# A change to a kernel

A Trainium2 kernel in raw Bass. Each change is traced through the code before it is run; then its result is given, and at the end why.

## The inputs

From the reference program:

~~~python
D_MODEL = 1024
BATCH = 1
SEQ = 512
DEPTH = 1
RET_HEADS = 4
RET_DK = 128
RET_DV = 256
RET_CHUNK = 128
ROPE_BASE = 10000.0
ATT_PATTERNS = ((128, 1), (512, 4), (2048, 16))
ATT_GROUPS = 3
ATT_HEADS_PER_GROUP = 4
ATT_HEADS = ATT_GROUPS * ATT_HEADS_PER_GROUP
ATT_DH = 128
ATT_QBLOCK = 128
REL_BUCKETS = 32
REL_MAX_EXACT = REL_BUCKETS // 2
REL_MAX_DIST = 2048
N_EXPERTS = 32
TOP_K = 4
D_EXPERT = D_MODEL
SWIGLU_LIMIT = 7.0
SWIGLU_ALPHA = 1.702
MOE_BLOCK = 128
EPS = 1e-6
GN_EPS = 1e-5
RET_QK_W = RET_HEADS * RET_DK
RET_V_W = RET_HEADS * RET_DV
ATT_W = ATT_HEADS * ATT_DH
ATT_OUT_W = ATT_HEADS_PER_GROUP * ATT_DH
IN_SPLITS = (RET_QK_W, RET_QK_W, RET_V_W, RET_V_W, ATT_W, ATT_W, ATT_W, D_MODEL, D_MODEL)
IN_W = 9728
MIX_WIDTH = D_MODEL
DA_HEADS = 4
DA_QK_DIM = 64
DA_V_DIM = 2 * DA_QK_DIM
DA_WIDTH = DA_HEADS * DA_V_DIM
GLA_HEADS = 4
GLA_V_DIM = 64
GLA_K_DIM = GLA_V_DIM // 2
GLA_WIDTH = GLA_HEADS * GLA_V_DIM
GLA_GATE_RANK = 16
GLA_GATE_NORM = 16.0
def setup_inputs(seed=0):
    out = dict(first_inputs(seed))
    for name, value in second_inputs(seed + 1).items():
        if name != "x":
            out[name + "_2"] = value
    for name, value in third_inputs(seed + 2).items():
        if name != "x":
            out[name + "_3"] = value
    return out
def setup_inputs(seed=0):
    import zlib
    import numpy as np
    out = dict(_drawn_inputs(seed))
    spreads = {}
    factors = {'b_mlp1': 5.074,
     'b_mlp2': 5.02,
     'rwkv_k_k_3': 6.966,
     'rwkv_ln_w_3': 8.0,
     'rwkv_ln_b_3': 8.0,
     'norm_final_3': 2.692}
    for name, (base, spread) in spreads.items():
        noise = np.random.default_rng([zlib.crc32(name.encode()), seed]).standard_normal(out[name].shape)
        drawn = base * np.exp(spread * noise) if base else spread * noise
        out[name] = jnp.asarray(drawn.astype(out[name].dtype))
    for name, factor in factors.items():
        out[name] = (out[name] * factor).astype(out[name].dtype)
    return out
~~~

## The kernel

This version passes the check below. Parts that the changes do not touch are left out, as marked.

~~~python
import math
from contextlib import ExitStack, contextmanager
from dataclasses import dataclass
from typing import Callable
import numpy as np
import concourse.bass as bass
from concourse import mybir
F32 = mybir.dt.float32
F32R = mybir.dt.float32r
I32 = mybir.dt.int32
ALU = mybir.AluOpType
ACT = mybir.ActivationFunctionType
# ... lines 13 to 15 left out
S = 512
NT = S // P
KD = D // P
# ... lines 19 to 26 left out
SPILLS = S * TOPK // CAP - 1
# ... lines 28 to 30 left out
SPLIT = ("ret", "gate_a", "ret_o", "att", "gate_b", "w_o", "b2_qkv", "b2_rest", "b2_out", "b2_up", "b2_down",
# ... lines 32 to 34 left out
        self.chunks, self.stages, self.span, self.slot_loads, self.landed_at = [], [], {}, [0] * RING, []
# ... lines 36 to 38 left out
        self.span[stage] = (first, n + 1)
# ... lines 40 to 54 left out
class Kit:
    def __init__(self, nc, ctx, A, out, stream):
        self.nc, self.ctx, self.A, self.out, self.stream, self.scoped = nc, ctx, A, out, stream, []
# ... lines 58 to 60 left out
        self.hT = self.sb(ctx, "hT", [P, KD, S])
        self.ident = self.sb(ctx, "identity", [P, P])
        self.ones = self.sb(ctx, "ones", [P, P])
        self.ps = ctx.enter_context(nc.psum_tensor("psum", [P, 8, 512], F32))
        self.landed = [self.sem(f"slot{i}_landed") for i in range(RING)]
        self.w = self.sb(ctx, "split_w", [P, 2, 2, HALF], F32R)
        self.rounded, self.split, self.first_used = self.sem("rounded"), self.sem("split"), self.sem("first_used")
        split = [n for n, stage in enumerate(stream.stages) if stage in SPLIT]
        self.split_no = {n: i for i, n in enumerate(split)}
# ... lines 70 to 72 left out
        self.act_evac, self.act_evac_n = self.sem("act_evac"), 0
        self.dve_evac, self.dve_evac_n = self.sem("dve_evac"), 0
# ... lines 75 to 81 left out
    def joined(self):
        with self.nc.Block() as self.block:
            yield
        self.block = None
# ... lines 86 to 92 left out
    def sb(self, ctx, name, shape, dt=F32):
        return ctx.enter_context(self.nc.sbuf_tensor(name, shape, dt))
    def gap(self, ctx, name, nbytes, side="left"):
        ctx.enter_context(self.nc.sbuf_tensor(f"{name}_gap", [P, nbytes // 4], F32, side=side))
# ... lines 97 to 127 left out
    def dve_link(self, ins):
        self.dve_order_n += 1
        ins.then_inc(self.dve_order, 1)
        self.nc.vector.wait_ge(self.dve_order, self.dve_order_n)
# ... lines 132 to 157 left out
def linear(K, stage, kind, src, per_unit, act=None, dve=None, act_runs_ahead=2):
# ... lines 159 to 163 left out
    flight = 8 // banks
    freed, freed0 = (K.dve_evac, K.dve_evac_n) if dve else (K.act_evac, K.act_evac_n)
    act0, dve0 = K.act_evac_n, K.dve_evac_n
# ... lines 167 to 225 left out
        self.K, self.nc = K, K.nc
# ... lines 227 to 263 left out
        self.first, self.kind, self.pair, self.norm = K.stream.span[stage][0], kind, pair, norm
# ... lines 265 to 274 left out
        K, nc = self.K, self.nc
# ... lines 276 to 296 left out
        self.first, self.pair = K.stream.span[stage][0], pair
# ... lines 298 to 305 left out
        K, n = self.K, self.first
# ... lines 307 to 316 left out
class SourceAhead(SplitAhead):
# ... lines 318 to 337 left out
    def products(self, pe):
        K, n, x = self.K, self.first, self.part_of(0)
        pe.wait_ge(K.split, self.number(n, 0))
# ... lines 341 to 348 left out
class SplitWeights(SplitAhead):
    def __init__(self, K, stage, last=None):
# ... lines 351 to 371 left out
    def ready(self, pe, n, place):
        pe.wait_ge(self.K.split, self.number(n, place))
        width = self.K.stream.chunks[n][0][0]
        return self.K.w[:, place, :, :].rearrange("p s (k n) -> p s k n", n=width)
    def used(self, ins, place):
# ... lines 377 to 384 left out
    def tiles(self, pe, n, pair, out, count=2):
# ... lines 386 to 421 left out
def linear_split(K, stage, kind, src, per_unit, act=None, dve=None, act_runs_ahead=2, paired=True, tiles=None,
# ... lines 423 to 429 left out
    flight = 8 // banks
    assert not tiles or units <= flight
    freed, freed0 = (K.dve_evac, K.dve_evac_n) if dve else (K.act_evac, K.act_evac_n)
    act0, dve0 = K.act_evac_n, K.dve_evac_n
# ... lines 434 to 436 left out
    with ExitStack() as ctx:
# ... lines 438 to 533 left out
                onward.low(po, KD - 2)
        def tensor(pe):
# ... lines 536 to 548 stand in the diff
                out = unit_banks(j)
                if j == 1:
# ... lines 551 to 603 left out
        def scalar(sc, follow=None):
            if lead:
                lead.scalar(sc, begin)
            def take(j):
                sc.wait_ge(K.chunk_used, first + (j + 1) * per_unit)
                if dve and j >= act_runs_ahead:
                    sc.wait_ge(K.dve_evac, dve0 + j - act_runs_ahead + 1)
                act(j, unit_banks(j)).then_inc(K.act_evac, 1)
# ... lines 612 to 616 left out
        def vector(ve, follow=None):
            if lead:
                lead.vector(ve, begin)
            def take(j):
                if act:
                    ve.wait_ge(K.act_evac, act0 + j + 1)
# ... lines 623 to 631 left out
                dve(j, unit_banks(j)).then_inc(K.dve_evac, 1)
# ... lines 633 to 653 left out
    if hold:
        return Stage(sync, pool, tensor, scalar, vector,
                     lambda eng, rows: eng.wait_ge(K.dve_evac, dve0 + (rows + 1) // 2),
                     lambda pe, j: pe.wait_ge(K.dve_evac, dve0 + units - 1 + j))
class Columns:
    def __init__(self, K, name, vectors, ctx, cols=None):
        self.K, self.vectors, self.at, r = K, vectors, {}, 0
# ... lines 661 to 667 left out
        self.loaded, self.turned, self.copied = (K.sem(f"{name}_{s}") for s in ("loaded", "turned", "copied"))
# ... lines 669 to 673 left out
        K, r = self.K, self.n
# ... lines 675 to 679 left out
class Norm:
    def __init__(self, K, name, ctx, scale, shift, dst=None, pair=None, xn=None, junk=None):
        self.K, self.nc, self.scale, self.shift, self.dst, self.pair = K, K.nc, scale, shift, dst, pair
        self.name, n_ = name, lambda s: K.sem(f"{name}_{s}")
        self.x_ready, self.squared, self.summed, self.var, self.root = (
            n_(s) for s in ("x_ready", "squared", "summed", "var", "root"))
        self.inverted, self.normed, self.turned, self.high = (n_(s) for s in ("inverted", "normed", "turned", "high"))
# ... lines 687 to 703 left out
    def act_tiles(self, sc):
# ... lines 705 to 710 left out
        def root(t):
            sc.wait_ge(self.var, t + 1)
            nc.scalar.activation(self.sd[:, t:t + 1], ss[:, 0, t:t + 1], ACT.Sqrt, scale=1.0 / D).then_inc(self.root, 1)
        def scale(t):
# ... lines 715 to 790 left out
        bias = self.shift[:, k:k + 1] if self.shift is not None else 0.0
        return self.nc.scalar.activation(out, self.K.ps[:, k, :], ACT.Identity, scale=self.scale[:, k:k + 1], bias=bias)
    def act_evac(self, sc):
# ... lines 794 to 807 left out
    def dve_evac(self, ve):
# ... lines 809 to 832 left out
class Modulation:
    def __init__(self, K, stage, ctx, c_cols, bias_cols, bias, gates, mods, gains, vector, sections, chunk, part_banks,
                 total_banks):
        self.K, self.nc, self.c, self.bias_cols, self.bias = K, K.nc, c_cols, bias_cols, bias
        self.gates, self.mods, self.gains, self.sections, self.chunk = gates, mods, gains, sections, chunk
        self.part_banks, self.total_banks = part_banks, total_banks
        n_ = lambda s: K.sem(f"{stage}_{s}")
        self.sig_done, self.cs_done, self.evac, self.loaded = n_("sig"), n_("cs"), n_("evac"), n_("loaded")
        self.copied, self.summed, self.mods_ready = n_("copied"), n_("summed"), n_("mods_ready")
# ... lines 842 to 857 left out
    def act_begin(self, sc):
        self.nc.scalar.activation(self.cv, self.c, ACT.Sigmoid).then_inc(self.sig_done, 1)
    def dve_constants(self, ve):
        K, nc = self.K, self.nc
# ... lines 862 to 874 left out
        K, ahead = self.K, len(self.part_banks)
# ... lines 876 to 898 left out
        K, nc, out, s = self.K, self.nc, self.total(i), self.sections[i]
# ... lines 900 to 910 left out
    def dve_mods(self, ve, i):
        nc, sec = self.nc, 3 * i
        bias = lambda sec: self.bias_cols[:, KD * (2 * i + sec % 3):KD * (2 * i + sec % 3) + KD]
        self.K.dve_link(nc.vector.tensor_tensor(self.mods[:, 2 * i + 1, :], self.cols[:, sec, :], bias(sec), ALU.add))
        self.K.dve_link(nc.vector.tensor_tensor(self.cols[:, sec + 1, :], self.cols[:, sec + 1, :], bias(sec + 1), ALU.add))
        nc.vector.scalar_tensor_tensor(self.mods[:, 2 * i, :], self.cols[:, sec + 1, :], 1.0, self.gains[i], ALU.add,
                                       ALU.mult).then_inc(self.mods_ready, 1)
# ... lines 918 to 922 left out
def enter(K, C, M, norm, onward):
# ... lines 924 to 926 left out
    with K.stage() as block:
# ... lines 928 to 937 left out
        def _(sc):
            C.sp(sc)
            sc.wait_ge(C.copied, 1)
            M.act_begin(sc)
# ... lines 942 to 948 left out
            sc.wait_ge(M.mods_ready, 1)
# ... lines 950 to 955 stand in the diff
        def _(pe):
# ... lines 957 to 968 left out
        def _(ve):
# ... lines 970 to 978 left out
            ve.wait_ge(M.mods_ready, 1)
# ... lines 980 to 982 left out
        self.K, self.nc, self.gain = K, K.nc, gain
        n_ = lambda s: K.sem(f"{name}_{s}")
# ... lines 985 to 1027 left out
class Turnover:
    def __init__(self, K, bias, lam, M, C3, r, gain, junk):
        self.K, self.nc, self.bias, self.lam, self.M, self.C3 = K, K.nc, bias, lam, M, C3
        self.r, self.gain, self.junk = r, gain, junk
        n_ = lambda s: K.sem(f"turnover_{s}")
# ... lines 1033 to 1040 left out
    def act_step(self, sc, j, i):
        K, nc = self.K, self.nc
        if (j, i) == (0, 2):
# ... lines 1044 to 1052 left out
            nc.scalar.activation(self.sd, self.sums, ACT.Sqrt, scale=1.0 / D).then_inc(self.root, 1)
# ... lines 1054 to 1060 left out
        K, nc, sums = self.K, self.nc, self.sums
# ... lines 1062 to 1083 left out
def enter_turned(K, dst, pair, asked):
    with ExitStack() as ctx:
        N = Norm(K, "b2_norm", ctx, K.mods3[:, 0, :], None, dst, pair, K.x)
        onward = Onward(K, "b2_qkv", "N", pair, N)
        with K.stage() as block:
# ... lines 1089 to 1103 left out
            def _(pe):
                pe.nop().then_inc(N.turned, KD)
                onward.products(pe)
def add_residual(K, stage, src, per_unit, gate=None, norm=None, final=None, guests=(), lead=None, parts=None, loads=None,
                 onward=None, source=None, asked=False, vacated=None, entry=None, made=None):
    nc = K.nc
    tiles, after = K.sem(f"{stage}_tiles"), norm or final
# ... lines 1111 to 1126 left out
    linear_split(K, stage, "N", src, per_unit, dve=dve, paired=False, tiles=tiles, after=after,
                 guests=guests, lead=lead, parts=parts, loads=loads, onward=onward, source=source, asked=asked,
                 vacated=vacated, entry=entry, made=made)
# ... lines 1130 to 1167 left out
def retention(K, pair, retpair, spare, name, rel, hot, jobs):
# ... lines 1169 to 1189 left out
        bias = BiasTables(K, name, ctx, rel, hot, jobs, AG * AH, 2,
                          [K.hT[:, a:a + 3, :].rearrange("p a n -> p (a n)") for a in (5, 2)])
        ps = K.ps
# ... lines 1193 to 1344 left out
    def vacated(pe, j):
        if j == 1:
            pe.wait_ge(low_done, RH)
    return bias, vacated
def sigmoid_gate(K, stage, pair, dst, vacated=None, room=None):
# ... lines 1350 to 1357 left out
        self.K, self.nc, self.rel, self.hot_dram, self.jobs, self.heads = K, K.nc, rel, hot_dram, jobs, heads
        n_ = lambda s: K.sem(f"{name}_{s}")
        self.loaded, self.row_done, self.ready, self.copied, self.stored, self.written, self.spread = (
            n_(s) for s in ("loaded", "row", "ready", "copied", "stored", "written", "spread"))
# ... lines 1362 to 1405 left out
        self.K, self.nc, n_ = K, K.nc, lambda s: K.sem(f"b2_lam_{s}")
# ... lines 1407 to 1421 left out
        K, nc, gq, lv = self.K, self.nc, self.gq, self.lv
# ... lines 1423 to 1431 left out
        K, nc = self.K, self.nc
# ... lines 1433 to 1435 left out
def dilated(K, pair, attT, T0, T12, M, tables, vacated):
# ... lines 1437 to 1440 left out
    proj, scores, softmax, transposed, p_ready, av, norm, o_turned, copied, biased, maxed, v_turned, v_ready = (
        K.sem(f"att_{n}") for n in names)
    scale = float(P) ** -0.5
    ps = K.ps
    with ExitStack() as ctx:
# ... lines 1446 to 1455 left out
        with K.stage() as block:
# ... lines 1457 to 1538 left out
            def _(sc):
# ... lines 1540 to 1546 left out
                for h in range(AH):
# ... lines 1548 to 1568 left out
                    for c in range(4):
                        u = 4 * h + c
                        sc.wait_ge(maxed, u + 1)
                        nc.scalar.activation(s[:, u % 2, :], s[:, u % 2, :], ACT.Exp, bias=nm[:, u % 2:u % 2 + 1],
                                             scale=1.0, accum_out=l[:, u % 2:u % 2 + 1]).then_inc(softmax, 1)
# ... lines 1574 to 1636 left out
        self.K, self.A, self.gates = K, A, gates
# ... lines 1638 to 1645 left out
        K, A = self.K, self.A
# ... lines 1647 to 1671 left out
        K, nc, raw, slots = self.K, self.K.nc, self.b1_raw, self.slots
# ... lines 1673 to 1708 left out
        mask, before = K.sb(ctx, "rt_mask", [P, NT + 2, E]), K.sb(ctx, "rt_before", [P, NT + 1, E])
# ... lines 1710 to 1720 left out
        spread = K.sb(ctx, "rt_spread", [P, 2, SPILLS])
# ... lines 1722 to 1884 left out
        self.K, self.nc, self.B = K, K.nc, bufs
        n_ = lambda s: K.sem(f"moe_{s}")
        self.used, self.high, self.low = n_("used"), n_("high"), n_("low")
        self.picked, self.placed, self.read, self.staged = n_("picked"), n_("placed"), n_("read"), n_("staged")
# ... lines 1889 to 1927 left out
    def dve_pick(self, ve, v, first=False):
# ... lines 1929 to 1938 left out
    def dve_stage(self, ve, v, first=False):
# ... lines 1940 to 1965 left out
    def dve_unit(self, ve, u, ahead=True):
# ... lines 1967 to 2018 left out
    def pool_gather(self, po, v, first=False):
# ... lines 2020 to 2043 left out
    def pool_unit(self, po, u, ahead=True):
# ... lines 2045 to 2053 left out
    def act_unit(self, sc, u, ahead=True):
# ... lines 2055 to 2099 left out
        nc, ps, B = self.nc, self.K.ps, self.B
# ... lines 2101 to 2169 left out
        self.bias = lambda t: K.ps[:, (4, 0, 6, 0)[t]:(4, 0, 6, 0)[t] + 2, :]
# ... lines 2171 to 2181 left out
        self.K, self.nc, self.B, self.X = K, K.nc, X.B, X
        n_ = lambda s: K.sem(f"last_{s}")
# ... lines 2184 to 2190 left out
        K, A = self.K, self.K.A
# ... lines 2192 to 2214 left out
        nc, K = self.nc, self.K
# ... lines 2216 to 2225 left out
        nc, K = self.nc, self.K
# ... lines 2227 to 2259 left out
    after, B, X, y_started = SplitAhead(K, last), mix.B, mix.X, mix.y_started
# ... lines 2261 to 2340 left out
def block1(K):
    nc, A = K.nc, K.A
    with ExitStack() as ctx:
# ... lines 2344 to 2346 left out
        C = Columns(K, "b1_cols", [("c", A["c"][0]), ("g_mix", A["g_mix"][0]), ("g_ffn", A["g_ffn"][0]),
                                   *mod_bias(A["b_ada"][0])], ctx)
        col = lambda key, n: C.cols[:, C.at[key]:C.at[key] + n]
# ... lines 2350 to 2352 left out
        with nc.sbuf_tensor("b1_merged", [P, KD, S], F32) as merged:
# ... lines 2354 to 2356 left out
            with ExitStack() as mid:
# ... lines 2358 to 2371 left out
                with nc.sbuf_tensor("b1_retpair", [P, 2, KD, S], F32R) as retpair:
# ... lines 2373 to 2377 left out
                with nc.sbuf_tensor("b1_attT", [P, AH, S], F32) as attT:
# ... lines 2379 to 2385 left out
                    with nc.sbuf_tensor("b1_gate_b", [P, KD, S], F32) as gb:
# ... lines 2387 to 2395 left out
            K.mods3 = K.later_ctx.enter_context(nc.sbuf_tensor("b3_mods", [P, 4, KD], F32, side="right"))
            with ExitStack() as leave:
                tables = RouteTables(K, routing, leave, A, gates[:, 1, :])
                norm = Norm(K, "b1_norm2", leave, mods[:, 2, :], mods[:, 3, :], K.hT)
                add_residual(K, "w_o", merged, 2, gate=gates[:, 0, :], norm=norm, loads=tables, source=source,
                             vacated=lambda pe, j: pe.wait_ge(K.dve_evac, dve1 + j + 1),
# ... lines 2402 to 2455 left out
DH, DQK, DV = 4, 64, 128
# ... lines 2457 to 2482 left out
def group_norm(K, name, view, groups, width, eps, centre=False):
    nc = K.nc
    var, root = K.sem(f"{name}_var"), K.sem(f"{name}_root")
    with ExitStack() as ctx:
# ... lines 2487 to 2489 left out
        spread = ms[:, :].unsqueeze(2).to_broadcast([P, groups, width])
# ... lines 2491 to 2507 left out
def turn_tiles(K, name, sources, dests, scale=None):
    nc = K.nc
    turned, copied = K.sem(f"{name}_turned"), K.sem(f"{name}_copied")
# ... lines 2511 to 2526 left out
def diff_attention(K, name, qT, kT, v, TB, neg_lam, a_out, ss, M, G):
    nc, ps = K.nc, K.ps
    scores, biased, maxed, softmax, mixed, turned, pT_ready, av, stored = (
# ... lines 2530 to 2533 left out
    with ExitStack() as ctx:
# ... lines 2535 to 2542 left out
        with K.stage() as block:
# ... lines 2544 to 2590 left out
            def _(sc):
                def soften(u):
                    b, n = u % 2, (u % NT + 1) * P
                    sc.wait_ge(maxed, u + 1)
                    for m in range(2):
                        nc.scalar.activation(s[:, b, m, 0:n], s[:, b, m, 0:n], ACT.Exp, bias=nm[:, b, m:m + 1],
                                             scale=1.0, accum_out=l[:, b, m:m + 1]).then_inc(softmax, 1)
# ... lines 2598 to 2650 left out
        self.K = K
# ... lines 2652 to 2658 left out
        K, A = self.K, self.K.A
# ... lines 2660 to 2669 left out
def rest_projections(K, pair, rest, glrT, qk, qkT, gq, r, bias):
    nc, ps = K.nc, K.ps
    first, last = K.stream.span["b2_rest"]
    lr, end = K.stream.span["b2_lr"]
    var, root, squared, normed, turned, copied, lr_copied, row_done, row_copied = (
        K.sem(f"rest_{n}") for n in "var root squared normed turned copied lr row rowcopied".split())
    act0, groups = K.act_evac_n, 2 * NT * 8
    with ExitStack() as ctx:
# ... lines 2678 to 2683 left out
        with K.stage() as block:
# ... lines 2685 to 2723 left out
            def _(sc):
                def evacuate(j):
# ... lines 2726 to 2730 left out
                    for t in range(NT):
                        ins = nc.scalar.activation(rest[:, j, t, :], ps[:, 4 * (j % 2) + t, 0:256], ACT.Copy,
                                                   scale=r[:, 1, t:t + 1])
# ... lines 2734 to 2743 left out
                for i in range(2 * DH):
                    sc.wait_ge(turned, i + 1)
                    nc.scalar.activation(qkT[:, i // DH, i % DH, :], ps[:, turn_bank[i], :], ACT.Identity,
                                         scale=gq if i < DH else 1.0, bias=0.0).then_inc(copied, 1)
# ... lines 2748 to 2768 left out
def mixture_tail(K, G, glrT, qk, rest, ss, pool_scale, mixedT):
# ... lines 2770 to 2781 left out
    with ExitStack() as ctx:
# ... lines 2783 to 2797 left out
        with K.stage() as block:
# ... lines 2799 to 2894 left out
            def _(sc):
# ... lines 2896 to 2903 left out
                nc.scalar.activation(flat(en), ps[:, 1, :], ACT.Exp, scale=-1.0).then_inc(expd, 1)
# ... lines 2905 to 3008 left out
class Later:
# ... lines 3010 to 3020 left out
    def col(self, key, n):
        return self.cols.cols[:, self.cols.at[key]:self.cols.at[key] + n]
def block2(K):
    nc, A = K.nc, K.A
    with ExitStack() as ctx:
        K.later = Later(K, K.later_ctx)
        C = Columns(K, "b2_cols", [("g1", A["attn_norm_g_2"][0]), ("g2", A["ffn_norm_g_2"][0]),
# ... lines 3028 to 3031 left out
        with ExitStack() as mix:
# ... lines 3033 to 3045 left out
            with ExitStack() as heads:
# ... lines 3047 to 3062 left out
                qkT = K.hT[:, :, :].rearrange("p (a h) n -> p a h n", a=2)
# ... lines 3064 to 3074 left out
        with nc.sbuf_tensor("b2_ffT", [P, FFN_T, S], F32) as ffT, ExitStack() as leave:
# ... lines 3076 to 3081 left out
HD = 64
# ... lines 3083 to 3086 left out
RW_H = 8
CT = P // RWKV_C
# ... lines 3089 to 3091 left out
def plan_block3(st, A):
# ... lines 3093 to 3100 left out
    for j in range(2):
        for c in range(2):
            st.add("b3_out", rows(A["w_out_3"][0], 4 * c, 4, 512 * j))
    plan_ffn(st, "b3", A["w_up_3"][0], 0, A["w_up_3"][0], FFN, A["w_down_3"][0])
class Prepare:
    def __init__(self, K, ctx, keep, feat, col):
        self.K, self.nc, self.feat, self.col = K, K.nc, feat, col
        n_ = lambda s: K.sem(f"rp_{s}")
        self.loaded, self.padded, self.folded, self.tanhd, self.vcopied, self.squared = (
# ... lines 3110 to 3116 stand in the diff
            n_(s) for s in ("scaled", "product", "bonus", "beta", "scanned", "grown", "shrunk"))
        right = lambda name, shape: keep.enter_context(K.nc.sbuf_tensor(f"b3_{name}", shape, F32, side="right"))
        self.sgT, self.bonus = right("sgT", [P, S]), right("bonus", [P, NT * RW_H])
        self.wend = right("wend", [P, RW_T, S // RWKV_C])
        self.vtok, self.beta = right("vtok", [P, NT, 512]), right("beta", [P, RW_T, S])
# ... lines 3122 to 3147 left out
    def pe_w(self, pe, w2, cs):
        if 0 in cs:
            pe.wait_ge(self.tanhd, 1)
            pe.wait_ge(self.cleared, 2)
# ... lines 3152 to 3162 left out
    def pe_spread(self, pe, selT):
        pe.wait_ge(self.inverse, 1)
        pe.wait_ge(self.loaded, 80)
        for c in range(RW_T):
            pe.wait_ge(self.a_sig, c + 1)
            self.nc.tensor.matmul(self.bank(c), selT[32 * c:32 * c + 2, :], self.beta[32 * c:32 * c + 2, 0, :],
                                  start=True, stop=True).then_inc(self.spread, 1)
    def pe_bonus(self, pe, c):
        pe.wait_ge(self.product, c + 1)
        for t in range(NT):
# ... lines 3173 to 3184 stand in the diff
        self.nc.scalar.activation(self.rn, self.rn, ACT.Sqrt).then_inc(self.root, 1)
    def act_sigmoids(self, sc):
        nc = self.nc
        nc.scalar.activation(self.sgT[:, :], self.feat[:, 13, :], ACT.Sigmoid)
# ... lines 3189 to 3197 left out
    def act_exps(self, sc, c):
        sc.wait_ge(self.scanned, c + 1)
        self.nc.scalar.activation(self.ld[:, c, :], self.a[:, c, :], ACT.Exp, scale=DECAY_SCALE).then_inc(self.grown, 1)
        sc.wait_ge(self.grown, c + 1)
        self.nc.scalar.activation(self.a[:, c, :], self.a[:, c, :], ACT.Exp, scale=-DECAY_SCALE).then_inc(self.shrunk, 1)
    def dve_begin(self, ve, w2, a2):
        K, nc = self.K, self.nc
        nc.vector.memset(self.hsel[:, 2:32], 0.0).then_inc(self.padded, 1)
        nc.vector.memset(w2[64:128, :], 0.0).then_inc(self.cleared, 1)
        nc.vector.memset(a2[0:64, :], 0.0).then_inc(self.cleared, 1)
# ... lines 3208 to 3214 left out
    def dve_unit(self, ve):
# ... lines 3216 to 3219 left out
        for c in range(RW_T):
            ve.wait_ge(self.spread, c + 1)
            nc.vector.scalar_tensor_tensor(self.alpha[:, c, :], self.k[:, c, :], self.one("k_k", c), self.bank(c),
                                           ALU.mult, ALU.mult).then_inc(self.unit, 1)
# ... lines 3224 to 3235 left out
    def dve_decayed(self, ve, c):
        nc = self.nc
        chunks = lambda rows: rows.rearrange("p (n q) -> p n q", q=RWKV_C)
        grown, shrunk = self.ld[:, c, :], self.a[:, c, :]
        ve.wait_ge(self.grown, c + 1)
        nc.vector.tensor_tensor(self.r[:, c, :], self.r[:, c, :], grown, ALU.mult)
        nc.vector.tensor_copy(self.wend[:, c, :], grown[:, RWKV_C - 1::RWKV_C])
        inner = chunks(self.alpha[:, c, :])[:, :, 1:]
# ... lines 3244 to 3253 stand in the diff
        self.bias = K.sb(ctx, "ff_bias", [4, 1])
        self.z, self.e = K.hT[0:4, 7, :], K.hT[0:4, 6, :]
        self.pick = K.hT[:, 5, :].rearrange("p (h n) -> p h n", n=P)
        self.read, self.absd, self.expd, self.lnd, self.summed, self.loaded, self.turned = (
            K.sem(f"ff_{n}") for n in "read abs exp ln summed loaded turned".split())
# ... lines 3259 to 3261 left out
        self.K.refill(sp, self.chunk, self.chunk + 1)
    def pe(self, pe):
# ... lines 3264 to 3270 stand in the diff
            for c in range(RW_T):
                ins = self.nc.tensor.transpose(self.K.ps[:, t, c * P:(c + 1) * P],
                                               self.feat[:, 8 + c, t * P:(t + 1) * P], self.K.ident[:, :])
        ins.then_inc(self.turned, 1)
    def act_step(self, sc, j, i):
        z, e = self.z, self.e
        if (j, i) == (7, 1):
            self.nc.scalar.activation(self.bias[:, 0:1], self.bias[:, 0:1], ACT.Tanh)
# ... lines 3279 to 3285 stand in the diff
            self.nc.scalar.activation(e, e, ACT.Exp, scale=-1.0).then_inc(self.expd, 1)
            sc.wait_ge(self.expd, 1)
            self.nc.scalar.activation(e, e, ACT.Ln, bias=1.0).then_inc(self.lnd, 1)
    def dve_step(self, ve, j, i):
        K, nc, z, e = self.K, self.nc, self.z, self.e
        if (j, i) == (0, 1):
            ve.wait_ge(self.read, 1)
# ... lines 3293 to 3300 left out
    def pe_spread(self, pe):
        pe.wait_ge(self.summed, 1)
        for h in range(4):
            ins = self.nc.tensor.matmul(self.K.ps[:, h, :], self.pick[:, h, :], self.K.hT[:, 7, :], start=True, stop=True)
        return ins
def prepare(K, F, neg_f, R):
    nc, ps = K.nc, K.ps
    spread = K.sem("ff_spread")
    with ExitStack() as ctx:
        w2, a2, selT = K.sb(ctx, "rp_w2", [P, 512]), K.sb(ctx, "rp_a2", [P, 512]), K.sb(ctx, "rp_selT", [P, P])
# ... lines 3311 to 3316 stand in the diff
                R.dve_begin(ve, w2, a2)
# ... lines 3318 to 3328 stand in the diff
            def _(pe):
                R.pe_w(pe, w2, (0, 1, 2))
# ... lines 3331 to 3333 left out
                F.pe_spread(pe).then_inc(spread, 1)
                R.pe_a(pe, a2)
                R.pe_spread(pe, selT)
def causal_attention(K, qkT, v, neg_f, y, R):
    nc, ps, A = K.nc, K.ps, K.A
    scores, biased, diag, maxed, softmax, turned, pT_ready, av, stored = (
        K.sem(f"ca_{n}") for n in "scores biased diag maxed softmax turned pT av stored".split())
    U, PLAIN = 4 * NT, 2 * NT
    with ExitStack() as ctx:
# ... lines 3343 to 3346 left out
        mask = K.sb(ctx, "ca_mask", [P, P])
        av_out = lambda u: ps[:, 6, (u % 2) * P:(u % 2 + 1) * P]
# ... lines 3349 to 3354 stand in the diff
                def score(u):
                    g, i = u // NT, u % NT
# ... lines 3357 to 3359 left out
                    for m in range(2):
                        r = slice(m * HD, (m + 1) * HD)
                        ins = nc.tensor.matmul(ps[:, 2 * (u % 2) + m, 0:(i + 1) * P], qkT[r, q, i * P:(i + 1) * P],
                                               qkT[r, k, 0:(i + 1) * P], start=True, stop=True)
                    ins.then_inc(scores, 1)
# ... lines 3365 to 3372 stand in the diff
                    pe.wait_ge(softmax, 2 * u + 2)
                    if u:
# ... lines 3375 to 3388 left out
                    if u:
                        pe.wait_ge(stored, u)
# ... lines 3391 to 3395 left out
                    ins.then_inc(av, 1)
            @block.scalar
            def _(sc):
                def soften(u):
                    n, b = (u % NT + 1) * P, u % 2
                    sc.wait_ge(maxed, u + 1)
                    for m in range(2):
# ... lines 3403 to 3408 stand in the diff
                for u in range(U):
                    n = (u % NT + 1) * P
                    sc.wait_ge(turned, u + 1)
                    if u:
                        sc.wait_ge(av, u)
# ... lines 3414 to 3421 left out
            def _(ve):
                def soften(u):
# ... lines 3424 to 3437 left out
                    nc.vector.scalar_tensor_tensor(s[:, b, :, 0:n], bank, float(HD) ** -0.5,
                                                   neg_f[:, 2 * g:2 * g + 2, 0:n], ALU.mult, ALU.add).then_inc(biased, 1)
# ... lines 3440 to 3448 left out
                for u in range(U):
# ... lines 3450 to 3458 left out
                    ve.wait_ge(av, u + 1)
                    nc.vector.tensor_tensor(y[:, i, g * P:(g + 1) * P].rearrange("p (m d) -> p m d", d=HD),
                                            av_out(u).rearrange("p (m d) -> p m d", d=HD),
                                            l[:, u % 4, :].unsqueeze(2).to_broadcast([P, 2, HD]), ALU.mult)\
                        .then_inc(stored, 1)
# ... lines 3464 to 3470 stand in the diff
            @block.vector
            def _(ve):
                nc.vector.memset(prev[:, :, :, 0:1], 0.0)
        def act(j, banks):
            return nc.scalar.activation(prev[:, j % 2, :, 1:], banks, ACT.Copy)
        def dve(j, banks):
            f = feat[:, 2 * j:2 * j + 2, :]
            K.dve_link(nc.vector.tensor_tensor(f, prev[:, j % 2, :, 0:S], banks, ALU.subtract))
            for i in range(2):
                n = 2 * j + i
                ins = nc.vector.scalar_tensor_tensor(feat[:, n, :], feat[:, n, :], mu[:, n:n + 1],
                                                     prev[:, j % 2, i, 1:], ALU.mult, ALU.add)
# ... lines 3483 to 3490 stand in the diff
        n_(s) for s in "ba ka turned baread karead tnew off x xready tx".split())
    filled, taken, ud, at_ready, un_ready, corr_done, rt_ready, g_done, g_ready, ch, s_ready, yd, y_ready = (
        n_(s) for s in "fill taken u at un corr rt g gready chain state y yready".split())
    loads0, joining = K.loads_n, n_("joining")
    H, L, C, W = RW_H, len(LEVELS), RWKV_C, CT
    BL = H * NT
    rho, kappa, alpha = (feat[:, 4 * i:4 * i + 4, :] for i in range(3))
    both_of = lambda p, c, q: feat[p, c:c + 9:8, q]
# ... lines 3499 to 3501 left out
    with ExitStack() as ctx:
# ... lines 3503 to 3506 left out
        R = K.sb(ctx, "rs_R", [P, NT, H, P])
        tok = K.sb(ctx, "rs_tokb", [P, NT, 2, 512])
        st = K.sb(ctx, "rs_st", [P, 2, RW_T, HD])
        abT, T, TT, X = (K.hT[:, 2 * i:2 * i + 2, :].rearrange("p a (b n) -> p (a b) n", n=C) for i in range(4))
# ... lines 3511 to 3521 left out
        y_last = lambda m: y[:, 2:4, :].rearrange("p t (c m d) -> p t m c d", m=2, d=HD)[:, :, m, :, :]
# ... lines 3523 to 3528 stand in the diff
            def _(pe):
# ... lines 3530 to 3535 left out
                def both(bank, lhs):
                    for t in range(NT):
                        ins = over_chunks(t, lambda c, cc, m, q: nc.tensor.matmul(
                            ps[rows(cc), bank + 2 * m + t // 2, (t % 2) * 256 + c * 64:(t % 2) * 256 + c * 64 + 64]
# ... lines 3540 to 3546 stand in the diff
                        pe.wait_ge(taken, f - 1)
                    out = ps[:, 6 + f % 2, :]
                    if i < 3:
                        for c in range(RW_T):
                            ins = nc.tensor.transpose(out[:, c * P:(c + 1) * P],
                                                      (alpha, beta, kappa)[i][:, c, t * P:(t + 1) * P], K.ident[:, :])
# ... lines 3553 to 3689 left out
                sc.wait_ge(yd, NT)
                nc.scalar.activation(y_last(0), y_bank(0), ACT.Copy).then_inc(y_ready, 1)
            @block.vector
            def _(ve):
                ve.wait_ge(K.loads, loads0 + 32)
                nc.vector.memset(st[:, 0, :, :], 0.0).then_inc(s_ready, 1)
                ve.wait_ge(ba_done, 1)
                K.dve_link(nc.vector.tensor_tensor(abT, by(0, 4, 2 * C)[:, :, C:], mask(1), ALU.mult))
                def make_off(l, m):
                    hs = slice(16 * m, 16 * m + 16)
# ... lines 3700 to 3708 left out
                nc.vector.transpose(T.rearrange("p b n -> p (b n)"), TT.rearrange("p b n -> p (b n)")).then_inc(turned, 2)
# ... lines 3710 to 3750 left out
                aside = {2 * CT: (weigh, 0), 2 * CT + 1: (weigh, 1), 2 * CT + 2: (weigh, 2), 2 * CT + 3: (weigh, 3),
# ... lines 3752 to 3769 left out
def rwkv_finish(K, y, ya, R, col, out, source, taps):
    nc, ps, A = K.nc, K.ps, K.A
    n_ = lambda s: K.sem(f"rf_{s}")
    loaded, ya_turned, ya_copied, v_turned, v_ready, gate_done = (
# ... lines 3774 to 3779 left out
    with ExitStack() as ctx:
# ... lines 3781 to 3785 left out
        spread = lambda a, h: a[:, h, :].unsqueeze(2).to_broadcast([P, groups, HD])
        with K.stage() as block:
# ... lines 3788 to 3793 left out
            def _(pe):
# ... lines 3795 to 3799 left out
                for c in range(RW_T):
# ... lines 3801 to 3803 left out
                    ins.then_inc(v_turned, 1)
# ... lines 3805 to 3823 left out
            def _(sc):
# ... lines 3825 to 3838 left out
                for c in range(RW_T):
# ... lines 3840 to 3843 left out
                    sc.wait_ge(v_turned, c + 1)
# ... lines 3845 to 3855 left out
            def _(ve):
                def centre(h):
                    K.dve_link(nc.vector.tensor_reduce(mean[:, h, :], part(y, h), AX, ALU.add))
                    K.dve_link(nc.vector.tensor_scalar(mean[:, h, :], mean[:, h, :], 1.0 / HD, None, ALU.mult))
                    nc.vector.tensor_tensor(part(y, h), part(y, h), spread(mean, h), ALU.subtract).then_inc(centred, 1)
# ... lines 3861 to 3865 left out
                def normalise(h):
                    ve.wait_ge(root, h + 1)
                    K.dve_link(nc.vector.reciprocal(ms[:, h, :], sd[:, h, :]))
                    nc.vector.tensor_tensor(part(y, h), part(y, h), spread(ms, h), ALU.mult).then_inc(normed, 1)
# ... lines 3870 to 3886 left out
def conv_up(K, stage, ctx, pair, cw, ffT):
# ... lines 3888 to 3890 left out
    copied, conv, sig, made = (K.sem(f"cu_{n}") for n in "copied conv sig made".split())
# ... lines 3892 to 3959 left out
def block3(K):
    nc, A = K.nc, K.A
    with ExitStack() as ctx:
        gates, mods, col = K.later.gates, K.later.mods, K.later.col
        ya, ffn = K.sb(ctx, "b3_ya", [P, NT, 512]), ctx.enter_context(ExitStack())
        with ExitStack() as mix:
            early = mix.enter_context(ExitStack())
            feat = K.sb(early, "b3_feat", [P, 14, S])
            with ExitStack() as att:
# ... lines 3969 to 3987 stand in the diff
            taps = (Columns(K, "b3_cw01", [("0", A["conv_w_3"][0, 0]), ("1", A["conv_w_3"][0, 1])], ffn),
                    Columns(K, "b3_cw2b", [("2", A["conv_w_3"][0, 2]), ("b", A["conv_b_3"][0])], ffn))
            rwkv_finish(K, y, ya, R, col, K.hT, source, taps)
        with ffn:
            with ExitStack() as leave:
                norm = Norm(K, "b3_norm2", leave, mods[:, 2, :], mods[:, 3, :], K.hT, pair)
                add_residual(K, "b3_out", K.hT, 2, gate=gates[:, 0, :], norm=norm, guests=taps, asked=True,
                             onward=Onward(K, "b3_up", "T", pair, norm), source=source)
# ... lines 3996 to 4111 left out
~~~

## The check

Each version is built for the chip and then run in the instruction-level simulator with its race detector on. The run must end, and the outputs must be finite and agree with the reference within bounds. A version can fail by a data race, a semaphore race, a deadlock, NaN or inf, wrong values, a read of memory that it has not written, or a refusal by the build. The simulator fills memory that was never written with NaN and refuses most reads of bytes that still belong to an earlier tile.

## Change 1, to the kernel above

~~~diff
--- before.py
+++ after.py
@@ -536,13 +536,14 @@
             if lead:
                 lead.tensor(pe)
             if aside:
+                vacated(pe, 1)
                 aside.pe(pe)
             for j in range(units):
                 if lead:
                     lead.free(pe, j)
                 if vacated and j < flight:
                     vacated(pe, j)
-                if aside and j == flight - 1:
+                if aside and j == 1:
                     pe.wait_ge(aside.read, 1)
                 if j >= flight:
                     pe.wait_ge(freed, freed0 + j - flight + 1)
@@ -950,6 +951,7 @@
             norm.act_evac(sc)
         @block.gpsimd
         def _(po):
+            po.wait_ge(M.mods_ready, 1)
             ahead.low_ahead(po)
             onward.low(po, 0)
         @block.tensor
@@ -3110,7 +3112,8 @@
             n_(s) for s in ("loaded", "padded", "folded", "tanh", "vcopied", "squared"))
         self.summed, self.clamped, self.root, self.inverse, self.spread, self.unit = (
             n_(s) for s in ("summed", "clamped", "root", "inverse", "spread", "unit"))
-        self.cleared = n_("cleared")
+        self.cleared, self.sums_read, self.decayed, self.bonus_read = (
+            n_(s) for s in ("cleared", "sumsread", "decayed", "bonusread"))
         self.selector, self.widened = n_("selector"), n_("widened")
         self.w_done, self.w_sig, self.a_done, self.a_sig = (n_(s) for s in ("w", "wsig", "a", "asig"))
         self.scaled, self.product, self.bonus_done, self.beta_done, self.scanned, self.grown, self.shrunk = (
@@ -3173,12 +3176,13 @@
             ins = self.nc.tensor.matmul(self.K.ps[:, 7, t * 8 + 2 * c:t * 8 + 2 * c + 2],
                                         self.beta[:, c, t * P:(t + 1) * P], self.hr[:, c, :], start=True, stop=True)
         ins.then_inc(self.bonus_done, 1)
-    def act_begin(self, sc):
+    def act_begin(self, sc, v_turned):
         nc = self.nc
         nc.scalar.activation(self.feat[0:64, 12, :], self.feat[0:64, 12, :], ACT.Tanh).then_inc(self.tanhd, 1)
         for c in range(RW_T):
             nc.scalar.activation(self.beta[:, c, :], self.k[:, c, :], ACT.Square, scale=self.one("k_k", c))\
                 .then_inc(self.squared, 1)
+        sc.wait_ge(v_turned, 1)
         nc.scalar.activation(self.vtok[:, :, :], self.K.ps[:, 0:4, :], ACT.Copy).then_inc(self.vcopied, 1)
     def act_root(self, sc):
         sc.wait_ge(self.clamped, 1)
@@ -3244,10 +3248,10 @@
         nc.vector.tensor_tensor(inner, inner, chunks(grown)[:, :, 0:RWKV_C - 1], ALU.mult)
         ve.wait_ge(self.shrunk, c + 1)
         nc.vector.tensor_tensor(self.beta[:, c, :], self.beta[:, c, :], shrunk, ALU.mult)
-        self.K.dve_link(nc.vector.tensor_tensor(self.k[:, c, :], self.k[:, c, :], shrunk, ALU.mult))
+        nc.vector.tensor_tensor(self.k[:, c, :], self.k[:, c, :], shrunk, ALU.mult).then_inc(self.decayed, 1)
     def dve_bonus(self, ve):
         ve.wait_ge(self.bonus_done, RW_T)
-        self.nc.vector.tensor_copy(self.bonus[:, :], self.K.ps[:, 7, 0:NT * RW_H])
+        self.nc.vector.tensor_copy(self.bonus[:, :], self.K.ps[:, 7, 0:NT * RW_H]).then_inc(self.bonus_read, 1)
 class ForgetRows:
     def __init__(self, K, ctx, feat):
         self.K, self.nc, (self.chunk, _), self.feat = K, K.nc, K.stream.span["b3_f"], feat
@@ -3264,7 +3268,7 @@
         K, w = self.K, self.K.slot(self.chunk, 4)
         K.wait_chunk(pe, self.chunk)
         for k in range(KD):
-            ins = self.nc.tensor.matmul(K.ps[0:4, 7, :], w[:, k, :], K.hT[:, k, :], start=(k == 0), stop=(k == KD - 1))
+            ins = self.nc.tensor.matmul(K.ps[0:4, 3, :], w[:, k, :], K.hT[:, k, :], start=(k == 0), stop=(k == KD - 1))
         ins.then_inc(K.chunk_used, 1)
     def pe_turn(self, pe):
         for t in range(NT):
@@ -3279,7 +3283,7 @@
         if (j, i) == (0, 1):
             sc.wait_ge(self.K.chunk_used, self.chunk + 1)
             sc.wait_ge(self.loaded, 16)
-            self.nc.scalar.activation(z, self.K.ps[0:4, 7, :], ACT.Identity, bias=self.bias[:, 0:1], scale=1.0)\
+            self.nc.scalar.activation(z, self.K.ps[0:4, 3, :], ACT.Identity, bias=self.bias[:, 0:1], scale=1.0)\
                 .then_inc(self.read, 1)
         if (j, i) == (2, 0):
             sc.wait_ge(self.absd, 1)
@@ -3311,6 +3315,7 @@
         with K.stage() as block:
             @block.sync
             def _(sp):
+                sp.wait_ge(K.dve_evac, K.dve_evac_n)
                 R.sp(sp, w2, a2, selT)
             @block.vector
             def _(ve):
@@ -3318,11 +3323,12 @@
                 R.dve_clamp(ve)
                 R.dve_inverse(ve)
                 ve.wait_ge(spread, 1)
-                nc.vector.tensor_copy(neg_f, ps[:, 0:4, :])
+                nc.vector.tensor_copy(neg_f, ps[:, 0:4, :]).then_inc(R.sums_read, 1)
                 R.dve_unit(ve)
             @block.scalar
             def _(sc):
-                R.act_begin(sc)
+                sc.wait_ge(K.dve_evac, K.dve_evac_n)
+                R.act_begin(sc, F.turned)
                 R.act_root(sc)
                 R.act_sigmoids(sc)
             @block.tensor
@@ -3349,6 +3355,7 @@
         with K.stage() as block:
             @block.sync
             def _(sp):
+                sp.wait_ge(R.spread, RW_T)
                 K.load(sp, mask[:, :], A["k_future"])
             @block.tensor
             def _(pe):
@@ -3365,8 +3372,10 @@
                 def idle(count):
                     for _ in range(count):
                         nc.tensor.matmul(ps[:, 7, 128:512], K.w[:, 0, 0, 0:P], K.w[:, 0, 1, 0:384], start=True, stop=True)
+                pe.wait_ge(R.sums_read, 1)
                 score(0)
                 score(1)
+                pe.wait_ge(R.unit, RW_T)
                 for u in range(U):
                     g, i = u // NT, u % NT
                     idle(4)
@@ -3403,6 +3412,7 @@
                         src, scale = (s[:, b, m, 0:n], 1.0) if u < PLAIN else (ps[:, 2 * b + m, 0:n], float(HD) ** -0.5)
                         nc.scalar.activation(s[:, b, m, 0:n], src, ACT.Exp, bias=nm[:, b, m:m + 1],
                                              scale=scale, accum_out=l[:, u % 4, m:m + 1]).then_inc(softmax, 1)
+                sc.wait_ge(R.spread, RW_T)
                 R.act_scale(sc, 0)
                 soften(0)
                 soften(1)
@@ -3464,7 +3474,8 @@
                     if u % 4 == 3:
                         R.dve_decayed(ve, u // 4)
                 R.dve_bonus(ve)
-def shifted_features(K, pair, feat, mu, aside):
+    return av, stored
+def shifted_features(K, pair, feat, mu, aside, vacated):
     nc = K.nc
     with nc.sbuf_tensor("rw_prev", [P, 2, 2, S + 1], F32) as prev:
         with K.stage() as block:
@@ -3483,8 +3494,8 @@
                 if i == 0:
                     K.dve_link(ins)
             return ins
-        linear_split(K, "b3_rw", "T", pair, 1, act=act, dve=dve, aside=aside)
-def rwkv_scan(K, feat, beta, decay_end, vtok, y, bonus):
+        linear_split(K, "b3_rw", "T", pair, 1, act=act, dve=dve, aside=aside, vacated=vacated)
+def rwkv_scan(K, feat, beta, decay_end, vtok, y, bonus, R_, used, read):
     nc, ps, A = K.nc, K.ps, K.A
     n_ = lambda s: K.sem(f"rs_{s}")
     ba_done, ka_done, turned, ba_read, ka_read, t_new, off_ready, xd, x_ready, tx = (
@@ -3523,6 +3534,7 @@
         with K.stage() as block:
             @block.sync
             def _(sp):
+                sp.wait_ge(used, 4 * NT)
                 K.load(sp, masks[:, :, :], A["k_rwkv"])
                 K.load(sp, id2[:, :], A["k_id2"])
             @block.tensor
@@ -3540,7 +3552,10 @@
                             .rearrange("p (a n) -> p a n", a=2), lhs[half(m), c, q], both_of(half(m), c, q),
                             start=True, stop=True))
                     return ins
+                pe.wait_ge(R_.decayed, RW_T)
                 both(0, beta).then_inc(ba_done, 1)
+                pe.wait_ge(read, 4 * NT)
+                pe.wait_ge(R_.bonus_read, 1)
                 def fill(f):
                     i, t = f // NT, f % NT
                     if f >= 2:
@@ -3969,19 +3984,23 @@
                 qkT = K.sb(att, "b3_qkT", [P, 8, S])
                 v = K.sb(att, "b3_v_", [P, 2, NT, 256])
                 F = ForgetRows(K, att, feat)
+                joint = ctx.enter_context(ExitStack())
+                joint.enter_context(K.joined())
                 with K.pair_ctx:
-                    pair = K.pair
+                    pair, act0 = K.pair, K.act_evac_n
                     linear_split(K, "b3_qk", "T", pair, 1,
                                  act=lambda j, b: nc.scalar.activation(qkT[:, 2 * j:2 * j + 2, :], b, ACT.Copy))
-                    linear_split(K, "b3_v", "N", pair, 1,
+                    linear_split(K, "b3_v", "N", pair, 1, vacated=lambda pe, j: pe.wait_ge(K.act_evac, act0 + 2 * j + 2),
                                  act=lambda j, b: nc.scalar.activation(v[:, j, :, :], b[:, :, 0:256], ACT.Copy))
-                    shifted_features(K, pair, feat, col("mu", 14), F)
+                    shifted_features(K, pair, feat, col("mu", 14), F,
+                                     lambda pe, j: pe.wait_ge(K.act_evac, act0 + 5 + j // 2))
                 nf = K.sb(att, "b3_negF", [P, 4, S])
                 R = Prepare(K, att, mix, feat, col)
                 prepare(K, F, nf[:, :, :], R)
-                causal_attention(K, qkT, v, nf, ya, R)
+                used, read = causal_attention(K, qkT, v, nf, ya, R)
             y = R.beta
-            rwkv_scan(K, feat, R.beta, R.wend[:, :, :], R.vtok, y, R.bonus)
+            rwkv_scan(K, feat, R.beta, R.wend[:, :, :], R.vtok, y, R.bonus, R, used, read)
+            joint.close()
             early.close()
             pair = K.sb(ffn, "b3_hpair", [P, 2, KD, S], F32R)
             source = SourceAhead(K, "b3_out", K.hT, pair, 2)
~~~

### Trace

1. The hunks.
 - `linear_split`: `vacated(pe, 1)` before `aside.pe(pe)`; the wait on `aside.read` moves from `j == flight - 1` to `j == 1`.
 - `enter`: the Pool queue waits `M.mods_ready >= 1`.
 - `Prepare`: new semaphores `sums_read`, `decayed`, `bonus_read`; `act_begin` waits `v_turned`; `k * shrunk` loses `dve_link` and increments `decayed`; the bonus copy increments `bonus_read`.
 - `ForgetRows`: row product moves from PSUM bank 7 to bank 3.
 - `prepare`: SP and ACT wait all of `dve_evac`; the `neg_f` copy increments `sums_read`.
 - `causal_attention`: waits on `R.spread`, `R.sums_read`, `R.unit`; returns `av, stored`.
 - `shifted_features`: takes `vacated`.
 - `rwkv_scan`: waits `used`, `decayed`, `read`, `bonus_read`.
 - `block3`: everything from `b3_qk` to the scan shares one `K.joined()` block, so the barriers between those stages go.

2. Is the Pool wait in `enter` a cycle? `mods_ready` is incremented by DVE's `dve_mods`; its printed inputs are `cols`, `bias` and `gains`. ACT and DVE in the same stage wait on the same value. The Pool work behind the wait is `low_ahead` and `onward.low`, weight splits for what follows. Nothing printed feeds them into the modulation, though parts of `enter` are left out.

3. PSUM handover between the three linears. `b3_qk` has 4 units of 2 banks (`qkT[:, 2*j:2*j+2]`, 8 rows), so `act_evac` reaches act0+4. `b3_v` has 2 units of 4 banks: unit 0 needs banks 0-3, held by qk units 0 and 1, and waits act0+2; unit 1 needs banks 4-7 and waits act0+4. Its own evacuations give act0+5 and act0+6. `b3_rw` has 7 units of 2 banks, flight 4: j=0,1 wait act0+5 (v unit 0, banks 0-3), j=2,3 wait act0+6 (banks 4-7). j=4 onward waits `dve_evac`. Every number matches the bank owner.

4. The forget row in bank 3. `vacated(pe, 1)` waits act0+5, so bank 3 has been read out. Unit 0 writes banks 0 and 1. Unit 1 writes 2 and 3 and waits `aside.read`. ACT increments `read` in step (0,1), waiting `chunk_used` for the F chunk and the bias load. Could ACT need unit 1 first? The step carries index j=0, and the call site is left out; its name puts it with unit 0. PE finishes unit 0 without `read`, so nothing printed closes a cycle. The write to `z` in `hT` follows `chunk_used`, after PE's reads of `hT`.

5. The `prev` buffer. DVE memsets column 0 of both halves, formerly behind a barrier. DVE itself reads it in `dve(j)`, after waiting `act_evac`. The Vector page of the Trainium skill warns that an adjacent same-engine read after write can be stale. Here a wait on ACT's evacuation of a PE product stands between, plus any splitting work; ACT writes columns 1 onward only. Whether an increment chain from DVE passes through PE depends on left-out split code. A small residual doubt remains here.

6. `prepare` against `pair` and `prev`, whose space is released. SP's loads into `w2`, `a2`, `selT` and ACT's first write wait all of `dve_evac`; the seventh unit's increment lies behind PE's last product and DVE's last read of `prev`. DVE's memsets sit behind its own wait for PE's last product. `act_begin`'s tanh reads `feat` 12, the last unit, covered too. The copy from banks 0-3 into `vtok` waits `F.turned >= 1`, incremented by the last transpose of `pe_turn`. `pe_w` waits `tanhd`, incremented before that new ACT wait, so no cycle follows as long as `pe_turn` precedes it; the old copy had no wait, which implies the turn belonged to the earlier stage.

7. `prepare` to attention. `score(0)` and `score(1)` write banks 0-3, from which DVE copies `neg_f`; PE waits `sums_read`. The loop then touches banks 4-7 (`idle` in 7, `av` in 6), where `bank(c)` may lie; PE waits `unit >= 4`, one increment per c. In `dve_unit` DVE needs only `spread` increments, which PE posts earlier. The `qkT` and `v` writes are covered by PE's earlier wait for act0+6.

8. Space of `w2`, `a2`, `selT` reused by the attention tiles. The mask load and ACT's `act_scale` wait `R.spread >= 4`, after PE's last read of those tiles and of `beta` rows. DVE's first write to `s` follows `scores`, later still on PE. `neg_f` to `soften` on DVE is ordered through `sums_read`, PE and `scores`.

9. Attention to scan, PSUM. `both(0, beta)` writes banks 0-3. PE has waited `softmax` to 32 by u=15, so ACT and DVE have read the scores. Its operands come from DVE: `decayed >= 4` needs the last multiply of c=3; `r`, `alpha` and `beta` updates precede it unlinked. Does that increment cover them? The PSUM page states that VectorE's queue is strict FIFO, and the Vector page states that the next operation, unless it is not held, starts only after the pipe empties. That closes it on the machine. Banks 6 and 7 are refilled after `read >= 16` and `bonus_read >= 1`, covering the last `av` read and the bonus copy.

10. Attention to scan, SBUF. Mask loads wait `av >= 16`: PE is done with `qkT`, `v` and the probabilities. DVE may still read `l`, `ld` and `a` for u=15. Do `masks` and `id2` overlap those? They are allocated in left-out lines; if first on the reopened stack, they fall on `qkT` (16 KiB), then `v` (8 KiB), before the later tiles. Exact placement cannot be formed. `tok` follows fills, behind `bonus_read`; `st` is DVE's own, behind the loads. Load counting: the attention mask's wait precedes `av` 16, so the two later loads cannot satisfy it early. `joint.close()` ends the block before `early.close()`.

11. Weighing. Each removed barrier has printed replacements with matching counts. The riskiest access is the `masks` load under DVE's last attention reads, closed by `sp.wait_ge(used, 4 * NT)` if it lands on `qkT` and `v`; next come the unlinked DVE writes read by `both`, closed by `pe.wait_ge(R_.decayed, RW_T)`. No certain fault appears, so a pass is forecast, with a data race as the main alternative.

Verdict before the run: it passes the check (chance of passing: 69 in 100).

### Result

The version failed with a data race.

~~~text
RaceCondition: Single-core race (core 0)
READ(split_w) without proper synchronization with prior op WRITE(split_w) which is Pool instruction #358, but this READ is only synchronized with Pool instructions through #357.
Prior Instruction I-13499 :  PL TensorTensor wait:S[rounded]>=219 out=[dt.float32r@split_w_set+1024:[[4096, 128], [1, 1024]]] in=[dt.float32@ring_set+10240:[[12288, 128], [1, 1024]], dt.float32@split_w_set:[[4096, 128], [1, 1024]]] op=AluOpType.subtract  update:S[split]++1
Current Instruction I-14132 :  PE Matmult wait:S[rp_unit]>=4 out=[dt.float32@psum_set+3712:[[4096, 128], [1, 384]]] in=[dt.float32r@split_w_set+1024:[[4096, 128], [1, 384]], dt.float32r@split_w_set:[[4096, 128], [1, 128]]] start_tensor_calc=True stop_tensor_calc=True tile_size=(128, 128) tile_position=(0, 0) 
~~~

## Trying a fix

The second line of the message makes PE read `split_w` while ordered only through Pool #357; #358 writes elements 1024 to 2047, which is `K.w[:, 0, 1, :]`. The reader covers 384 columns there and 128 at offset 0: `idle` in `causal_attention`, first run after `pe.wait_ge(R.unit, RW_T)`. Pool reads the ring at 10240, and its own wait is `rounded >= 219`. With a 2048-element slot this is the first half of slot 5, and 219 = 2 * 109 + 1 gives split chunk 109, place 0. PE has not waited for it, so it is likely the first `b3_out` chunk, split ahead at the end of `b3_rw`. The barriers removed by `joint.enter_context(K.joined())` ordered it. PE must wait on `K.split` for that half. Waiting before the first `idle` also covers any later dummy read of place 0.

~~~diff
--- before.py
+++ after.py
@@ -3377,4 +3377,5 @@
                 score(1)
                 pe.wait_ge(R.unit, RW_T)
+                pe.wait_ge(K.split, 2 * K.split_no[K.stream.span["b3_out"][0]] + 1)
                 for u in range(U):
                     g, i = u // NT, u % NT
~~~

The wait reaches PE before its first dummy product and counts the Pool increment attached to the conflicting write, which itself follows the rounding of the high half. Pool could finish that split before the old barrier, so no cycle with attention is expected. The risk is the count: it rests on two halves per chunk and on `b3_out` being chunk 109. The first reported race may also hide another at a removed barrier, especially around scan storage. Chance of passing: 70 in 100.

The patched version failed with a data race.

~~~text
RaceCondition: Single-core race (core 0)
WRITE(rs_st) without proper synchronization with prior op READ(ca_l) which is DVE instruction #2009, but this WRITE is only synchronized with DVE instructions through #2008.
Prior Instruction I-14879 : DVE TensorTensor wait:S[ca_av]>=16 out=[dt.float32@b3_ya_set+1920:[[2048, 128], [1, 128]]] in=[dt.float32@psum_set+3200:[[4096, 128], [1, 128]], dt.float32@ca_l_set+6:[[8, 128], [1, 2], [0, 64]]] op=AluOpType.mult  update:S[ca_stored]++1
Current Instruction I-16864 : DVE Memset wait:S[loads]>=560 out=[dt.float32@rs_st_set:[[512, 128], [1, 256]]] mode=Const constant=0  update:S[rs_state]++1
~~~

### A second try, on top of the first

The first fault is gone and another that it hid now shows: no `split_w` race is reported, and the run reaches `rwkv_scan`. There DVE's `memset(st[:, 0, :, :], 0.0)` writes `rs_st` on bytes of the released `ca_l`, while DVE #2009 reads `ca_l` in the last `y` multiply of `causal_attention`. That multiply waits `ca_av >= 16` and increments `ca_stored`. The memset waits only `loads >= 560`; the loads wait `used`, that is `av >= 16`, which comes before the multiply. So the shared block of `K.joined()` leaves DVE synchronized through #2008. DVE has to wait `read >= 4 * NT`, the sixteenth `stored`. `decayed` and `bonus_read` are waited there too, as a precaution.

~~~diff
--- before.py
+++ after.py
@@ -3709,4 +3709,7 @@
             def _(ve):
                 ve.wait_ge(K.loads, loads0 + 32)
+                ve.wait_ge(read, 4 * NT)
+                ve.wait_ge(R_.decayed, RW_T)
+                ve.wait_ge(R_.bonus_read, 1)
                 nc.vector.memset(st[:, 0, :, :], 0.0).then_inc(s_ready, 1)
                 ve.wait_ge(ba_done, 1)
~~~

All three counts come from earlier work on DVE's own queue: 16 `stored`, 4 `decayed`, 1 `bonus_read`. None needs anything from the scan, so no cycle arises, and the memset is then ordered after DVE's last attention reads. PE already waits the same three values. What remains is a scan write in a left-out line, by ACT or Pool, onto released attention tiles, or a third race further on at the removed barriers. Chance of passing: 68 in 100.

The patched version passed the check.

The runs confirm both orders: PE after Pool's split, and the scan's memset after DVE's last attention read (the patched version was not run on a chip). The waits cure both faults. The `read` and `decayed` waits add nothing behind `bonus_read`, whose increment follows both of theirs on DVE, and no run tested any of the three alone. The first try's `b3_out` and its count rested on left-out lines.

## Why change 1 failed

The rule that decides the case comes from the messages: an access must be ordered after the earlier conflicting one, on another queue or, as here on DVE, on its own. Before the change the ends of the separate stages gave that order to Pool's advance split and to the reuse of attention's storage. Among the added waits none named `K.split`, and none made DVE wait for its own last attention reads. For that second pair queue order alone does not satisfy the check; an increment of the reader, or of a later compute instruction on its queue, waited for directly or through another queue, or an explicit drain or a barrier such as the old stage ends gave, has to come before the bytes are written again. On the machine DVE's queue is strict FIFO, and the last `dve_decayed` and the bonus copy stand between the read and the memset, so that overwrite was probably harmless there; this is an inference.

On a chip the product is likely harmless: no printed line reads columns 128 to 511 of bank 7 before `fill` reuses the bank. Not run.

The trace in hindsight. Step 7 went wrong. It visited `idle` but wrote only "`idle` in 7", treating it as a PSUM writer, and never asked about its two operands. The printed code shows that `K.w` is handed over by a semaphore: `ready` waits `K.split` before it returns a view of `K.w`. Step 11's claim that each removed barrier has printed replacements therefore failed for Pool's split, which none of the attention hunks waits for.

Step 10 missed the second fault. Its "`st` is DVE's own, behind the loads" left DVE's earlier accesses to queue order alone. It did ask about DVE's use of `l` for u=15, but only against `masks` and `id2`; the same question had to be put to `st`. Step 11's claim failed for this pair too.

Step 9's order stands in the check, but "closes it on the machine" says more than its reason gives. It rested unlinked DVE writes on the pipe emptying, while the Vector page of the Trainium skill says that this drain is not a data-visibility fence. Neither message reports that place, and the patched version keeps those lines; its simulator pass settles nothing about the chip.

To carry over. When stages are merged and their barriers go, list the operands of every instruction, dummy matmuls included, and check that each shared buffer's writer on another queue, here the split-ahead on Pool, is waited for, directly or through another wait. Check too that the first write to storage taken over from a finished stage is ordered after that stage's last reads and writes of those bytes, those of the same engine included.
